# A change to a kernel

A Trainium2 kernel in raw Bass. Each change is traced through the code before it is run; then its result is given, and at the end why.

## The inputs

From the reference program:

~~~python
D_MODEL = 1024
BATCH = 1
SEQ = 512
DEPTH = 2
DEC_BATCH = 1
DEC_SEQ = 64
PAST_LEN = 256
CHUNK = 64
Q_BLOCK = 128
N_HEADS = 8
Q_LORA = 256
KV_LORA = 128
NOPE_DIM = 64
ROPE_DIM = 32
V_DIM = 64
QK_DIM = NOPE_DIM + ROPE_DIM
ATTN_W = N_HEADS * V_DIM
POOL_W = D_MODEL - ATTN_W
POOL_WINDOWS = (2, 4, 8, 16)
POOL_GROUPS = len(POOL_WINDOWS)
POOL_GC = POOL_W // POOL_GROUPS
POOL_HIST = max(POOL_WINDOWS) - 1
IN_W = Q_LORA + KV_LORA + ROPE_DIM + POOL_W
MIX_W = ATTN_W + POOL_W
D_FF = 128 * ((8 * D_MODEL // 3 + 127) // 128)
N_EXPERTS = 8
TOP_K = 2
D_EXPERT = D_FF // 2
N_DENSE = (DEPTH + 1) // 2
N_MOE = DEPTH // 2
ROPE_THETA = 10000.0
EPS = 1e-6
ATTN_SCALE = QK_DIM ** -0.5
NEG_INF = -1e30
kernel_name = 'hymba_mla_pool_stream_step'
~~~

## The kernel

This version passes the check below. Parts that the changes do not touch are left out, as marked.

~~~python
from contextlib import ExitStack
import concourse.bass as bass
from concourse import mybir
ALU = mybir.AluOpType
ACT = mybir.ActivationFunctionType
F32 = mybir.dt.float32
U32 = mybir.dt.uint32
F32R = mybir.dt.float32r
AX = mybir.AxisListType
P = 128
D = 1024
KD = D // P
T_P, T_S = 512, 64
T = T_P + T_S
HALF = T // 2
DEPTH = 2
PAST = 256
CHUNK = 64
NH = 8
Q_LORA, KV_LORA = 256, 128
NOPE, ROPE, VD = 64, 32, 64
QK = NOPE + ROPE
LAT = Q_LORA + KV_LORA + ROPE
POOL_G = 4
HIST = 15
N_EXP = 8
F_EXP = 1408
KF = F_EXP // P
W_GU = (512, 512, 384)
W_DN = 512
GRP_T = 3
GRP = GRP_T * P
MAX_OVER = 2
# ... lines 34 to 39 stand in the diff
NORM_N = T // NORM_T
N_DENSE_PARTS = 2
# ... lines 42 to 44 left out
TILES = [(t * P, min(P, T - t * P)) for t in range((T + P - 1) // P)]
KEYS = T_P + PAST + T_S
KTILES = [(t * P, min(P, KEYS - t * P)) for t in range((KEYS + P - 1) // P)]
NT, NKT = len(TILES), len(KTILES)
EXT = HIST + T_P + HIST + T_S
S_AT = HIST + T_P
SLOTS = 5
SLOT = 2 * KF * P
# ... lines 53 to 59 left out
S_BUF, P_BUF = 3, 2
# ... lines 61 to 87 left out
for kind, _ in EVENTS:
# ... lines 89 to 95 left out
def build(nc, d, o):
    with ExitStack() as ctx:
        def sb(name, shape, dt=F32):
            return ctx.enter_context(nc.sbuf_tensor(name, shape, dt))
        def sem(name):
            return ctx.enter_context(nc.semaphore(name))
        PS = ctx.enter_context(nc.psum_tensor("PS", [P, 8, 512], F32))
        big = sb("big", [P, SLOTS * SLOT + KD * T])
        ring = big[:, 0:SLOTS * SLOT].rearrange("p (s n) -> p s n", s=SLOTS)
        x = sb("x", [P, KD, T])
        hT = big[:, SLOTS * SLOT:].rearrange("p (k t) -> p k t", k=KD)
# ... lines 107 to 113 left out
        ident = sb("ident", [P, P])
        ones = sb("ones", [P, P])
        eps = sb("eps", [P, 1])
        cs = sb("cs", [P, 2, NT, ROPE])
        ptab = sb("ptab", [P, POOL_G, 16])
        gmix = sb("gmix", [P, DEPTH, 2, KD])
        glat = sb("glat", [P, DEPTH, 3])
# ... lines 121 to 127 stand in the diff
        topi = sb("topi", [P, NT, 8], U32)
        topf = sb("topf", [P, NT, 8])
# ... lines 130 to 142 stand in the diff
        tab = sb("tab", [P, 16], U32)
# ... lines 144 to 149 stand in the diff
        mixer_only = ctx.enter_context(ExitStack())
        def msb(name, shape, dt=F32):
            return mixer_only.enter_context(nc.sbuf_tensor(name, shape, dt))
        work = msb("work", [P, NH * (T + KEYS) + NKT * 512])
# ... lines 154 to 159 stand in the diff
        uE = msb("uE", [P, POOL_G, EXT])
        win = msb("win", [P, 2, EXT])
        rstd = msb("rstd", [P, T])
# ... lines 163 to 193 left out
        hg_hi = sb("hg_hi", [P, KD, GRP], F32R)
        hg_lo = sb("hg_lo", [P, KD, GRP], F32R)
        mt_hi = sb("mt_hi", [P, KF, GRP], F32R)
        mt_lo = sb("mt_lo", [P, KF, GRP], F32R)
        expert_ring = big[:, 0:MOE_SLOTS * MOE_SLOT].rearrange("p (s n) -> p s n", s=MOE_SLOTS)
        rest = big[:, MOE_SLOTS * MOE_SLOT:]
# ... lines 200 to 206 stand in the diff
        const_in, x_in = sem("const_in"), sem("x_in")
        past_in = sem("past_in")
        out_sem = sem("stored")
        slot_full = [sem(f"slot_full{i}") for i in range(SLOTS)]
        expert_full = [sem(f"expert_full{i}") for i in range(MOE_SLOTS)]
        setup = sem("setup")
        gains_set = sem("gains_set")
        silu_c = sem("silu_c")
        ada_done, row_done, modT_done, mod_done, amod_done = sem("ada_done"), sem("row_done"), sem("modT_done"), sem("mod_done"), sem("amod_done")
        lat_in, mod_in = [sem("lat_in0"), sem("lat_in1")], sem("mod_in")
        c_in, c_cleared, wpool_in = sem("c_in"), sem("c_cleared"), sem("wpool_in")
# ... lines 218 to 220 left out
        h_prompt, h_sample = sem("h_prompt"), sem("h_sample")
# ... lines 222 to 227 left out
        v_copied = sem("v_copied")
        s_done, max_done, exp_done, pT_done, pT_copied, pv_done, o_scaled, o_T, o_copied = (
            sem("s_done"), sem("max_done"), sem("exp_done"), sem("pT_done"), sem("pT_copied"), sem("pv_done"), sem("o_scaled"),
            sem("o_T"), sem("o_copied"))
        mask_in = sem("mask_in")
        y_done, x_done = sem("y_done"), sem("x_done")
        silu_done, mid_done, acc_done = (
            sem("silu_done"), sem("mid_done"), sem("acc_done"))
        h_split_hi, h_split_lo, dw_split_hi, dw_split_lo, mid_split_hi, mid_split_lo, dense_unit = (
            sem("h_split_hi"), sem("h_split_lo"), sem("dw_split_hi"), sem("dw_split_lo"), sem("mid_split_hi"), sem("mid_split_lo"),
# ... lines 238 to 247 stand in the diff
            sem("gsilu"), sem("gmid"), sem("m_T"), sem("m_hi"), sem("m_lo"), sem("y_copied"), sem("y_stored"))
        back_in, weighed, back_T, added = [sem(f"back_in{t}") for t in range(NT)], sem("weighed"), sem("back_T"), sem("added")
        act_chain, dve_chain, pool_chain = sem("act_chain"), sem("dve_chain"), sem("pool_chain")
# ... lines 251 to 257 stand in the diff
            if u < 2 * KF:
                return u // 2, u % 2 * D, D
# ... lines 260 to 268 stand in the diff
                self.eng, self.s, self.n = eng, s, 0
            def step(self, ins):
                ins.then_inc(self.s, 1)
                self.n += 1
            def sync(self):
                self.eng.wait_ge(self.s, self.n)
        @block.sync
        def _(sp):
# ... lines 277 to 304 left out
            def store_caches(l):
# ... lines 306 to 312 left out
                sp.dma_start(o["pool"][l, :, :, 0, :], uE[:, :, S_AT - HIST:S_AT]).then_inc(out_sem, 16)
                sp.dma_start(o["pool"][l, :, :, 1, :], uE[:, :, EXT - HIST:EXT]).then_inc(out_sem, 16)
            sp.dma_start(cT[:], d["c"]).then_inc(c_in, 16)
            sp.dma_start(ident[:], d["ident"]).then_inc(c_in, 16)
            for n in range(SLOTS):
                fill_ada(n)
            for dst, src in ((bada, "b_ada"), (gmix, "g_norm")):
                sp.dma_start(dst[:], d[src]).then_inc(mod_in, 16)
            sp.dma_start(x[:], d["x"]).then_inc(x_in, 16)
            for n in range(SLOTS, 2 * ADA_PARTS):
# ... lines 323 to 330 stand in the diff
                for j in range(2):
                    sp.dma_start(grow[:, l, j, :], d["g_rope"][l, j].partition_broadcast(P)).then_inc(const_in, 16)
# ... lines 333 to 338 left out
            sp.dma_start(work[QK:QKM, 0:NH * (T + KEYS)], d["chunk_mask"]).then_inc(mask_in, 16)
# ... lines 340 to 353 left out
            sp.wait_ge(out_sem, 16 * 6)
# ... lines 355 to 357 left out
            sp.dma_start(work[QK:QKM, 0:NH * (T + KEYS)], d["chunk_mask"]).then_inc(mask_in, 16)
            sp.dma_start(wpool[:], d["w_pool"][1]).then_inc(wpool_in, 16)
            sp.wait_ge(d_done, 4)
            sp.dma_start(uE[:, :, S_AT:S_AT + HIST], d["hist"][1]).then_inc(past_in, 16)
            store_caches(1)
            for j in range(4):
                fill(f"o{j}", 1, d["w_o"][1, j], 2 * D)
# ... lines 365 to 370 stand in the diff
                a, w = UNIT_AT[u], UNIT_COLS[u]
                if isinstance(e, int):
                    src = d["e_w"][e, a * P:(a + w) * P].rearrange("(p n) -> p n", p=P)
                else:
# ... lines 375 to 395 stand in the diff
                with sp.If(n_over > j):
                    e = sp.value_load(tab[0:1, 10 + j:11 + j], min_val=0, max_val=N_EXP - 1)
                    for u in range(UNITS_G):
                        expert_unit(e, u, (N_EXP + j) * UNITS_G + u - MOE_SLOTS + 1)
            for u in range(2):
                expert_unit(0, u, n_over * UNITS_G + N_EXP * UNITS_G + u - MOE_SLOTS + 1)
            for t, (at, n) in enumerate(TILES):
                sp.wait_ge(added, t + 1)
                sp.dma_start(o["y"][:, :, at:at + n], x[:, :, at:at + n]).then_inc(out_sem, 16)
            sp.wait_ge(out_sem, 16 * (6 * DEPTH + NT))
        @block.tensor
        def _(pe):
# ... lines 408 to 448 left out
            def mixer(l):
                def latents(t):
# ... lines 451 to 455 left out
                    for k in range(KD):
                        kind = f"t{k // 4}"
# ... lines 458 to 616 left out
            def ffn(l):
# ... lines 618 to 631 left out
                for e in range(N_DENSE_PARTS):
                    for u in range(2 if e == 0 else 0, DENSE_UNITS):
                        g = e * DENSE_UNITS + u
                        pe.wait_ge(dw_split_lo, g + 1)
                        if u < 2 * KF:
# ... lines 637 to 639 left out
                            bank, ks, n, a_hi, a_lo = 4 * (c % 2) + 2 * w, range(KD), KD, h_hi, h_lo
                        else:
# ... lines 642 to 651 left out
                            bank, ks, n, a_hi, a_lo = 2 * (m % 4), (range(6, KF) if j else range(6)), KF, mid_hi, mid_lo
                        for h in range(2):
                            for q, k in enumerate(ks):
# ... lines 655 to 689 stand in the diff
            def group(i):
                n = pe.value_load(tab[0:1, bass.ds(i, 1)], min_val=1, max_val=GRP_T)
# ... lines 692 to 696 left out
                for u, (w, c, j) in enumerate(EXPERT_UNITS):
                    if u in PAIR_AT:
                        q = PAIR_AT[u]
                        pe.wait_ge(gmid, i * 3 + q // 2 + 1)
                        pe.wait_ge(*((m_lo, i * N_TURNS + q) if q else (g_lo, (i + 1) * GRP_T)))
                    if u in ROWS_AT:
                        if ROWS_AT[u] == 0:
                            pe.wait_ge(m_lo, (i + 1) * N_TURNS)
                        turn_group(i + 1, ROWS_AT[u])
# ... lines 706 to 711 stand in the diff
                        if j == 0:
                            pe.wait_ge(gmid if c else gsilu, i * 3 + 3)
                        if c == 0:
                            pe.wait_ge(m_lo, i * N_TURNS + 2 * j + 2)
                    rows, cols = unit_rows(u)
# ... lines 717 to 733 left out
                    for t in range(GRP_T - 1, 0, -1):
                        with pe.If(n > t):
                            body(t)
                    body(0).then_inc(unit_done, 1)
# ... lines 738 to 744 stand in the diff
                        group(r * (N_EXP // 2) + q)
                n_over = pe.value_load(tab[0:1, 12:13], min_val=0, max_val=MAX_OVER)
# ... lines 747 to 775 left out
        def _(act):
# ... lines 777 to 795 left out
            def squares(n):
                act.activation(idle[:], eps[:], ACT.Sqrt)
                for m in range(KD):
# ... lines 799 to 804 left out
                    act.activation(sqx[:, m % 2, :] if m else rstd[:], x[:, m, :], ACT.Square).then_inc(squared, 1)
                    if n == 1 and 3 <= m < 6:
# ... lines 807 to 812 stand in the diff
                    squares(n)
                act.wait_ge(ms_done, n + 1)
                act.activation(rms[:, 0, :], PS[0:NORM_T, 6, 0:NORM_N], ACT.Sqrt, bias=eps[0:NORM_T, :], scale=1.0 / D).then_inc(rms_done, 1)
                act.wait_ge(mod_done, 6 * l + 3 * which + 2)
                act.wait_ge(amod_done, n + 1)
                for k in range(KD):
                    act.wait_ge(hn_done, KD * n + k + 1)
                    act.activation(hT[:, k, 0:T_P], hT[:, k, 0:T_P], ACT.Identity, bias=mod[:, l, 24 * which + k, 0:1],
                                   scale=amod[:, l, which, k, 0:1]).then_inc(h_prompt, 1)
# ... lines 822 to 837 left out
            def mixer(l):
# ... lines 839 to 865 left out
                for j in range(QKT):
                    n = TILES[j][1] if j < NT else KTILES[j - NT][1]
                    b0 = Q_BANK[j % 2]
# ... lines 869 to 924 left out
            def heads_out(l, j):
                at, n = TILES[j] if j < NT else KTILES[j - NT]
                dst = (qT if j < NT else kT)[0:QK, :, at:at + n]
                for h in range(2):
                    act.wait_ge(qk_T, 2 * (QKT * l + j) + h + 1)
                    src = PS[0:QK, 4 + (2 * j + h) % 2, :].rearrange("p (b t) -> p b t", b=4)[:, :, 0:n]
                    act.activation(dst[:, 4 * h:4 * h + 4, :], src, ACT.Copy,
                                   scale=g96[:, l, (0 if j < NT else 1):(1 if j < NT else 2)]).then_inc(qk_copied, 1)
            def ffn(l):
                for e in range(N_DENSE_PARTS):
                    for u in range(DENSE_UNITS):
# ... lines 936 to 940 left out
                        if u < 2 * KF and u % 2 == 1:
                            c, b0 = u // 2, 4 * (u // 2 % 2)
# ... lines 943 to 947 left out
                        if 2 <= u <= 2 * KF and u % 2 == 0:
                            c = u // 2 - 1
                            act.wait_ge(mid_done, e * KF + c + 1)
                            act.copy(mid_hi[:, c, :], mid[:, c % 2, :]).then_inc(mid_split_hi, 1)
# ... lines 952 to 955 left out
            def split_unit(i, u):
                i, u = i + u // UNITS_G, u % UNITS_G
                act.wait_ge(expert_full[u % MOE_SLOTS], (i * (UNITS_G // MOE_SLOTS) + u // MOE_SLOTS + 1) * 16)
                if not isinstance(i, int) or i or u >= 3:
# ... lines 960 to 968 stand in the diff
                    with act.If(n > 1):
                        for a in after:
                            act.wait_ge(*a)
                        op(GRP_T).then_inc(s, 1)
# ... lines 973 to 976 left out
                for u in range(UNITS_G):
# ... lines 978 to 983 left out
                    if u < 12 and u % 4 == 2:
                        c = u // 4
                        cols = W_GU[c]
                        left = [[(y_stored, (i + 1) * 16)], [], [(m_T, i * N_TURNS + 2)]][c]
                        wide(lambda q: act.activation(mg[:, c % 2, 0:q, 0:cols], PS[:, 0:q, 0:cols], ACT.Silu),
                             gsilu, *left, (unit_done, i * UNITS_G + u))
                    if u == 17:
# ... lines 991 to 1009 stand in the diff
                        group(r * (N_EXP // 2) + q)
                n_over = act.value_load(tab[0:1, 12:13], min_val=0, max_val=MAX_OVER)
# ... lines 1012 to 1031 left out
        def _(dve):
# ... lines 1033 to 1100 left out
            def mixer(l):
# ... lines 1102 to 1131 left out
                for j in range(QKT):
# ... lines 1133 to 1149 left out
                    if j < NT:
                        for g in range(2):
                            src = PS[0:n, b0 + g, 0:384].rearrange("p (h c) -> p h c", h=4)
# ... lines 1153 to 1172 left out
                def copy_probs(u):
# ... lines 1174 to 1178 left out
                    src, dst = PS[:, S_BUF + u % P_BUF, :], probT[:, u % P_BUF, :]
# ... lines 1180 to 1207 left out
                for m in range(KD):
                    dve.wait_ge(y_done, KD * l + m + 1)
                    add_gated(2 * (m % 3), l, m, 16, x_done)
                    if m:
# ... lines 1212 to 1220 stand in the diff
                chain.step(dve.tensor_tensor(logit[0:T_S, 4, :], v[0:T_S, 4, :], br[0:T_S, :], ALU.add))
                chain.sync()
# ... lines 1223 to 1229 left out
                dve.tensor_tensor(tw[:, :, 0:1], top[:, :, 1:2], top[:, :, 0:1], ALU.subtract).then_inc(tw_done, 1)
                chain.sync()
                each = lambda a: a.unsqueeze(1).to_broadcast([P, NT, N_EXP])
# ... lines 1233 to 1244 stand in the diff
                chain.sync()
                big = over[:, 2, :]
# ... lines 1247 to 1282 left out
                dve.tensor_copy(tab[:, 0:14], tabf[:, 0:14]).then_inc(tab_ready, 1)
                dve.wait_ge(top_done, 1)
                chain.step(dve.tensor_scalar(tw[:, :, 2:3], tw[:, :, 1:2], 1.0, None, ALU.add))
                chain.sync()
# ... lines 1287 to 1303 stand in the diff
                def wide(op, s, *after):
                    with dve.If(n > 1):
                        for a in after:
                            dve.wait_ge(*a)
                        op(GRP_T).then_inc(s, 1)
# ... lines 1309 to 1312 left out
                for u in range(UNITS_G):
# ... lines 1314 to 1321 left out
                                                         ALU.subtract), m_lo, (m_hi, i * N_TURNS + PAIR_AT[u] + 1))
                    if u in ROWS_AT:
# ... lines 1324 to 1336 stand in the diff
                n_over = dve.value_load(tab[0:1, 12:13], min_val=0, max_val=MAX_OVER)
                with dve.If(n_over > 0):
# ... lines 1339 to 1341 left out
                for t, (at, n) in enumerate(TILES):
                    for j in range(2):
                        dve.tensor_scalar(weigh[0:n, t, j, 0:n], ident[0:n, 0:n], tw[0:n, t, 3 - j:4 - j], None, ALU.mult).then_inc(weighed, 1)
# ... lines 1345 to 1355 left out
            def ffn(l):
# ... lines 1357 to 1361 left out
                for e in range(N_DENSE_PARTS):
                    for u in range(DENSE_UNITS):
# ... lines 1364 to 1366 left out
                        if turned:
                            c, b0 = u // 2 - 1, 4 * ((u // 2 - 1) % 2)
# ... lines 1369 to 1384 left out
                dve.memset(uE[:, :, 0:HIST], 0.0).then_inc(setup, 1)
# ... lines 1386 to 1391 stand in the diff
            modulation(0)
            for m in range(KD):
                sum_squares(0, m)
            modulation(1)
            for l in range(DEPTH):
                norm(2 * l)
                if l == 0:
                    dve.wait_ge(const_in, 16 * CONSTS)
# ... lines 1400 to 1406 left out
        def _(pool):
# ... lines 1408 to 1425 left out
            def windows(l):
                pool.wait_ge(setup, l + 1)
                pool.wait_ge(past_in, 64 * (l + 1))
                for b in range(POOL_G):
# ... lines 1430 to 1432 left out
                    src = uE[:, b, :]
                    for i in range(b + 1):
                        dst = win[:, (b + b - i) % 2, :]
# ... lines 1436 to 1439 left out
                        src = dst
                    pool.tensor_tensor(src[:, HIST:HIST + 16], src[:, HIST:HIST + 16], ptab[:, b, :], ALU.mult).then_inc(win_done, 1)
            def rope_keys(l):
                for j in range(NKT):
                    n = KTILES[j][1]
                    jj = j + NT
                    pool.wait_ge(qk_T, 2 * (QKT * l + jj - 1))
# ... lines 1447 to 1455 stand in the diff
                    pool.wait_ge(const_in, 16 * CONSTS)
                tables(l)
# ... lines 1458 to 1482 stand in the diff
                n = gather(i + 1)
                dst = y_dst.rearrange("(g t p) n -> g p t n", t=GRP_T, p=P)[bass.ds(i, 1)].rearrange("a p t n -> (a p) t n")
                with pool.If(n > 1):
                    pool.wait_ge(y_copied, i * 2 + 4)
                    pool.dma_start(dst, yg).then_inc(y_stored, 16)
                with pool.Else():
                    pool.wait_ge(y_copied, i * 2 + 4)
                    pool.dma_start(dst[:, 0:1, :], yg[:, 0:1, :]).then_inc(y_stored, 16)
            groups = pool.value_load(tab[0:1, 13:14], min_val=N_EXP, max_val=N_EXP + MAX_OVER)
            pool.wait_ge(y_stored, (groups + 1) * 16)
# ... lines 1493 to 1499 left out
def constants():
    import numpy as np
    inv = (1.0 / (10000.0 ** (np.arange(0, ROPE, 2, dtype=np.float32) / np.float32(ROPE)))).astype(np.float32)
    pos = np.concatenate([np.arange(T_P), PAST + np.arange(T_S), np.zeros(NT * P - T)]).astype(np.float32)
    ang = (pos[:, None] * inv[None, :]).astype(np.float32).astype(np.float64)
    c, s = np.cos(ang), np.sin(ang)
    cs = np.stack([np.concatenate([c, c], 1), np.concatenate([-s, s], 1)]).astype(np.float32)
    cs = cs.reshape(2, NT, P, ROPE).transpose(2, 0, 1, 3)
    ptab = np.ones((P, POOL_G, 16), np.float32)
# ... lines 1509 to 1511 left out
    iota8 = np.tile(np.arange(N_EXP, dtype=np.float32), (P, 1))
    p = np.arange(P)
    before = (p[:, None] < p[None, :]).astype(np.float32)
    e = np.arange(N_EXP)
    econst = np.tile(np.stack([e, GRP * e, N_EXP - 1 - e]).astype(np.float32), (P, 1, 1))
    tok_id = (np.arange(NT)[None, :] * P + p[:, None]).astype(np.float32)
    chunk = np.arange(T_P) // CHUNK
    at = 2 * np.arange(MASKS)[:, None]
    mask_q, mask_k = np.zeros((MASKS, T)), np.zeros((MASKS, KEYS))
# ... lines 1521 to 1527 stand in the diff
    from concourse.bass_utils import run_bass_kernel_spmd
    a = {k: np.asarray(v) for k, v in inp.items()}
    cols = lambda v: v.reshape(-1, v.shape[-1] // P, P)
    x = np.concatenate([a["x_prompt"][0], a["x_sample"][0]], 0)
# ... lines 1532 to 1558 left out
    arrays = {
        "x": x.T.reshape(KD, P, T).transpose(1, 0, 2),
        "c": c.T.reshape(KD, P, 2).transpose(1, 0, 2),
        "ada": a["w_ada"].reshape(DEPTH, ADA_PARTS, 2, P, 6, D).transpose(0, 4, 1, 3, 2, 5).reshape(ADA_JOBS, ADA_PARTS, P, -1),
        "b_ada": cols(a["b_ada"]).transpose(2, 0, 1),
        "g_norm": np.stack([cols(a["g_mix"]), cols(a["g_ffn"])], 1).transpose(3, 0, 1, 2),
        "g_lat": np.concatenate([cols(a["g_q_lat"]), cols(a["g_kv_lat"])], 1).transpose(2, 0, 1),
# ... lines 1566 to 1572 stand in the diff
        "hist": a["state_pool"][:, 0].reshape(DEPTH, HIST, POOL_G, P).transpose(0, 3, 2, 1),
        "w_t0": w_lat[:, :, 0:4].reshape(DEPTH, P, -1),
        "w_t1": w_lat[:, :, 4:8].reshape(DEPTH, P, -1),
# ... lines 1576 to 1598 left out
~~~

## The check

Each version is built for the chip and then run in the instruction-level simulator with its race detector on. The run must end, and the outputs must be finite and agree with the reference within bounds. A version can fail by a data race, a semaphore race, a deadlock, NaN or inf, wrong values, a read of memory that it has not written, or a refusal by the build. The simulator fills memory that was never written with NaN and refuses most reads of bytes that still belong to an earlier tile.

## Change 1, to the kernel above

~~~diff
--- before.py
+++ after.py
@@ -34,6 +34,7 @@
 N_LIST = N_EXP + MAX_OVER + 1
 MOE_SLOTS = 6
 MOE_SLOT = 2048
+V_END = 2 * 3 * MOE_SLOT
 N_TURNS = (KF + 1) // 2
 DENSE_UNITS = 2 * KF + 2 * KD
 NORM_T = 96
@@ -121,7 +122,6 @@
         g96 = sb("g96", [QK, DEPTH, 2])
         grow = sb("grow", [P, DEPTH, 2, ROPE])
         pscale = sb("pscale", [P, DEPTH, POOL_G])
-        wr = sb("wr", [P, KD, N_EXP])
         br = sb("br", [P, N_EXP])
         logit = sb("logit", [P, NT, N_EXP])
         top = sb("top", [P, NT, 8])
@@ -130,13 +130,12 @@
         iota8 = sb("iota8", [P, N_EXP])
         tw = sb("tw", [P, NT, 4])
         oh = sb("oh", [P, 2, NT, N_EXP])
-        picked = sb("picked", [P, NT, N_EXP])
+        picked = sb("picked", [P, NT + 1, N_EXP])
         rank = sb("rank", [P, NT + 1, N_EXP])
         over = sb("over", [P, 6, N_EXP])
         pos_e = sb("pos_e", [P, 2, NT, N_EXP])
         pos_f = sb("pos_f", [P, 2, NT])
         pos = sb("pos", [P, 2, NT], U32)
-        lists = sb("lists", [N_LIST * GRP_T, P])
         slot_tok = sb("slot_tok", [P, N_LIST * GRP_T], U32)
         group_tok = sb("group_tok", [P, GRP_T], U32)
         tabf = sb("tabf", [P, 16])
@@ -144,6 +143,10 @@
         before = sb("before", [P, P])
         econst = sb("econst", [P, 3, N_EXP])
         tok_id = sb("tok_id", [P, NT])
+        tok_u = sb("tok_u", [P, NT], U32)
+        fold = sb("fold", [P, N_EXP])
+        iota = sb("iota", [P, P])
+        place0 = sb("place0", [P, NT])
         qtab = sb("qtab", [P, 2, NT, ROPE])
         ktab = sb("ktab", [P, 2, NT, ROPE])
         zeros = sb("zeros", [P, D // 8])
@@ -154,6 +157,8 @@
         qT = work[0:QKM, 0:NH * T].rearrange("p (h t) -> p h t", h=NH)
         kT = work[0:QKM, NH * T:NH * (T + KEYS)].rearrange("p (h t) -> p h t", h=NH)
         V = work[:, NH * (T + KEYS):].rearrange("p (t n) -> p t n", t=NKT)
+        wr = work[:, V_END:V_END + KD * 32].rearrange("p (k n) -> p k n", k=KD)
+        found0 = work[:, V_END + KD * 32:V_END + KD * 32 + GRP_T * NT * P].rearrange("p (g t n) -> p g t n", g=GRP_T, t=NT)
         w_lat = work[:, NH * (T + KEYS):NH * (T + KEYS) + KD * LAT]
         qlT = msb("qlT", [P, 2, T])
         ckvT = msb("ckvT", [P, KEYS])
@@ -200,7 +205,7 @@
         mg = rest[:, 0:GRP_T * D].rearrange("p (b t n) -> p b t n", b=2, t=GRP_T)
         yg = rest[:, 0:GRP_T * D].rearrange("p (t n) -> p t n", t=GRP_T)
         hg = rest[:, GRP_T * D:2 * GRP_T * D].rearrange("p (t n) -> p t n", t=GRP_T)
-        h_rows = big[:, SLOTS * SLOT - 2 * D:SLOTS * SLOT].rearrange("p (t n) -> p t n", t=2)
+        h_rows = big[:, SLOTS * SLOT - NT * D:SLOTS * SLOT].rearrange("p (t n) -> p t n", t=NT)
         back = big[:, 2 * MOE_SLOT:2 * MOE_SLOT + 2 * NT * P + 8 * D]
         weigh = back[:, 0:2 * NT * P].rearrange("p (t k n) -> p t k n", t=NT, k=2)
         found = back[:, 2 * NT * P:].rearrange("p (t k n) -> p t k n", t=4, k=2)
@@ -238,10 +243,11 @@
             sem("dense_unit"))
         lg_done, top_done, tw_done, picked_done, rank_done, pos_done, tab_ready = (
             sem("lg_done"), sem("top_done"), sem("tw_done"), sem("picked_done"), sem("rank_done"), sem("pos_done"), sem("tab_ready"))
-        rows_T, rows_copied, scattered, list_in, list_T, list_done = (
-            sem("rows_T"), sem("rows_copied"), sem("scattered"), sem("list_in"), sem("list_T"), sem("list_done"))
-        rows_stored = [sem("rows_stored0"), sem("rows_stored1")]
-        zero_set, y_cleared = sem("zero_set"), sem("y_cleared")
+        rows_T, rows_copied, rows_stored, scattered, list_in = (
+            sem("rows_T"), sem("rows_copied"), sem("rows_stored"), sem("scattered"), sem("list_in"))
+        wr_in, lg_copied, found0_done, list0_done, tok0_done = (
+            sem("wr_in"), sem("lg_copied"), sem("found0_done"), sem("list0_done"), sem("tok0_done"))
+        zero_set, y_cleared, first_in = sem("zero_set"), sem("y_cleared"), [sem(f"first_in{t}") for t in range(GRP_T)]
         gathered, gtok_done, g_T, g_hi, g_lo = sem("gathered"), sem("gtok_done"), sem("g_T"), sem("g_hi"), sem("g_lo")
         hi_done, lo_done, unit_done = sem("hi_done"), sem("lo_done"), sem("unit_done")
         gsilu, gmid, m_T, m_hi, m_lo, y_copied, y_stored = (
@@ -251,7 +257,7 @@
         PARTS = N_DENSE_PARTS
         row_dst = nc.dram_tensor("h_rows", (T, D), F32, kind="Internal").ap()
         y_dst = nc.dram_tensor("y_slots", ((N_LIST - 1) * GRP, D), F32, kind="Internal").ap()
-        list_dst = nc.dram_tensor("slot_list", (N_LIST * GRP, 1), F32, kind="Internal").ap()
+        list_dst = nc.dram_tensor("slot_list", (N_LIST * GRP, 1), U32, kind="Internal").ap()
         def dense_buffers(g):
             return (dw3_hi, dw3_lo) if g == 2 else (dw_hi[:, g % 2, :], dw_lo[:, g % 2, :])
         def dense_half(u):
@@ -260,9 +266,10 @@
             m, j = (u - 2 * KF) // 2, u % 2
             return KF + m // 2, (m % 2) * KF * P + j * 6 * P, (KF - 6 if j else 6) * P
         ROUNDS = [0, 1, 2, 2 + N_DENSE_PARTS, 3 + N_DENSE_PARTS]
+        ROW_BANK, FIRST_BANK = (4, 2, 6, 4, 2), (6, 4, 6)
         U_BANK, Q_BANK, O_BANK, POOL_BANK = 6, (2, 0), (5, 6), (1, 2, 0, 7)
         QKT = NT + NKT
-        CONSTS = 17
+        CONSTS = 19
         block = ctx.enter_context(nc.Block())
         class Chain:
             def __init__(self, eng, s):
@@ -323,8 +330,8 @@
                 fill_ada(n)
             for q in range(2):
                 sp.dma_start(w_lat[:, 4 * LAT * q:4 * LAT * (q + 1)], d[f"w_t{q}"][0]).then_inc(lat_in[q], 16)
-            for dst, src in ((cs, "cs"), (ptab, "ptab"), (glat, "g_lat"), (pscale, "pool_scale"), (wr, "w_router"), (iota8, "iota8"),
-                             (before, "before"), (econst, "econst"), (tok_id, "tok_id")):
+            for dst, src in ((cs, "cs"), (ptab, "ptab"), (glat, "g_lat"), (pscale, "pool_scale"), (iota8, "iota8"), (before, "before"),
+                             (econst, "econst"), (tok_id, "tok_id"), (tok_u, "tok_u"), (fold, "fold"), (iota, "iota")):
                 sp.dma_start(dst[:], d[src]).then_inc(const_in, 16)
             for l in range(DEPTH):
                 sp.dma_start(g96[0:NOPE, l, :], d["g_nope"][l]).then_inc(const_in, 16)
@@ -365,6 +372,8 @@
             sp.wait_ge(zero_set, 2)
             sp.dma_start(y_dst.rearrange("(p g) (h n) -> p (g h) n", p=P, h=8),
                          zeros[:].unsqueeze(1).to_broadcast([P, 8 * (N_LIST - 1) * GRP_T, D // 8])).then_inc(y_cleared, 16)
+            sp.wait_ge(y_done, KD + 1)
+            sp.dma_start(wr, d["w_router"]).then_inc(wr_in, 16)
             def expert_unit(e, u, split):
                 if split is not None:
                     sp.wait_ge(lo_done, split)
@@ -375,21 +384,22 @@
                     src = d["e_w"][bass.ds(e, 1), a * P:(a + w) * P].rearrange("a (p n) -> (a p) n", p=P)
                 sp.dma_start(expert_ring[:, u % MOE_SLOTS, 0:w], src).then_inc(expert_full[u % MOE_SLOTS], 16)
             for u in range(MOE_SLOTS):
-                if u == MOE_SLOTS - 1:
+                if u == 4:
                     for t, (at, n) in enumerate(TILES):
                         sp.wait_ge(rows_copied, t + 1)
-                        sp.dma_start(row_dst[at:at + n, :], h_rows[0:n, t % 2, :]).then_inc(rows_stored[t % 2], 16)
-                    for j in range(2):
-                        sp.wait_ge(rows_stored[j], 16 * len(range(j, NT, 2)))
+                        sp.dma_start(row_dst[at:at + n, :], h_rows[0:n, t, :]).then_inc(rows_stored, 16)
+                    sp.wait_ge(rows_stored, 16 * NT)
                 for s_ in range(u * MOE_SLOT // SLOT, ((u + 1) * MOE_SLOT - 1) // SLOT + 1):
                     sp.wait_ge(*released(*[(k, n) for k, n, r in CHUNKS if r == s_][-1]))
                 expert_unit(0, u, None)
-            sp.wait_ge(scattered, 16 * 2 * NT)
-            sp.dma_start(lists[:], list_dst.rearrange("(g p) o -> g (p o)", p=P)).then_inc(list_in, 16)
             for e in range(N_EXP):
                 for u in range(UNITS_G):
                     if e or u >= MOE_SLOTS:
                         expert_unit(e, u, e * UNITS_G + u - MOE_SLOTS + 1)
+                    if e == 0 and u == 9:
+                        sp.wait_ge(scattered, 16 * 2 * NT)
+                        sp.dma_start(slot_tok[:], list_dst.rearrange("(g p) o -> p (g o)", p=P),
+                                     allow_slow_non_contiguous=True).then_inc(list_in, 16)
             sp.wait_ge(tab_ready, 1)
             n_over = sp.value_load(tab[0:1, 12:13], min_val=0, max_val=MAX_OVER)
             for j in range(MAX_OVER):
@@ -655,35 +665,61 @@
                                 mm = products(g, bank, h, q, k, a_hi, a_lo, n)
                         mm.then_inc(dense_unit, 1)
             def turn_rows():
-                pe.wait_ge(h_prompt, KD * (2 * DEPTH))
-                pe.wait_ge(h_sample, KD * (2 * DEPTH))
+                def turn_row(t, k):
+                    at, n = TILES[t]
+                    b = ROW_BANK[t]
+                    return pe.transpose(PS[0:n, b + k // 4, (k % 4) * P:(k % 4 + 1) * P], hT[:, k, at:at + n], ident[:])
+                def row_tile(t):
+                    if t >= 3:
+                        pe.wait_ge(rows_copied, t - 2)
+                    for k in range(KD):
+                        mm = turn_row(t, k)
+                    mm.then_inc(rows_T, 1)
+                def list_tile(g):
+                    pe.wait_ge(found0_done, g + 1)
+                    if g == 2:
+                        pe.wait_ge(tok0_done, 1)
+                    for t in range(NT):
+                        mm = pe.matmul(PS[:, g % 2, 0:1], found0[:, g, t, :], tok_id[:, t:t + 1], start=(t == 0), stop=(t == NT - 1))
+                    mm.then_inc(list0_done, 1)
+                pe.wait_ge(wr_in, 16)
+                for k in range(KD):
+                    pe.wait_ge(h_prompt, KD * (2 * DEPTH - 1) + k + 1)
+                    pe.wait_ge(h_sample, KD * (2 * DEPTH - 1) + k + 1)
+                    c = 32 * (k % 4)
+                    for h in range(2):
+                        mm = pe.matmul(PS[c:c + 32, h, 0:HALF], wr[:, k, :], hT[:, k, h * HALF:(h + 1) * HALF], start=(k < 4), stop=(k >= 4))
+                    if k == KD - 1:
+                        mm.then_inc(lg_done, 1)
+                    for t in range(2):
+                        mm = turn_row(t, k)
+                        if k == KD - 1:
+                            mm.then_inc(rows_T, 1)
+                pe.wait_ge(lg_copied, 2)
                 for t, (at, n) in enumerate(TILES):
-                    for k in range(KD):
-                        mm = pe.matmul(PS[0:n, 0, t * N_EXP:(t + 1) * N_EXP], hT[:, k, at:at + n], wr[:, k, :],
-                                       start=(k == 0), stop=(k == KD - 1))
+                    mm = pe.matmul(PS[0:n, 0, t * N_EXP:(t + 1) * N_EXP], rstd[:, at:at + n], fold[:], start=True, stop=True)
                 mm.then_inc(lg_done, 1)
-                for t, (at, n) in enumerate(TILES):
-                    if t >= 2:
-                        pe.wait_ge(rows_copied, t - 1)
-                    for k in range(KD):
-                        mm = pe.transpose(PS[0:n, 2 + 2 * (t % 2) + k // 4, (k % 4) * P:(k % 4 + 1) * P], hT[:, k, at:at + n], ident[:])
-                    mm.then_inc(rows_T, 1)
+                row_tile(2)
                 pe.wait_ge(picked_done, 1)
-                for t in range(NT):
-                    cols = PS[:, 1, t * N_EXP:(t + 1) * N_EXP]
-                    mm = pe.matmul(cols, before[:], picked[:, t, :], start=True, stop=(t == 0))
-                    for q in range(t):
-                        mm = pe.matmul(cols, ones[:], picked[:, q, :], start=False, stop=(q == t - 1))
-                for t in range(NT):
-                    mm = pe.matmul(PS[:, 1, NT * N_EXP:(NT + 1) * N_EXP], ones[:], picked[:, t, :], start=(t == 0), stop=(t == NT - 1))
+                flat = picked[:].rearrange("p t e -> p (t e)")
+                for q in range(NT + 1):
+                    mm = pe.matmul(PS[:, 1, q * N_EXP:(NT + 1) * N_EXP], ones[:] if q else before[:], flat[:, 0:(NT + 1 - q) * N_EXP],
+                                   start=(q == 0), stop=(q == NT))
                 mm.then_inc(rank_done, 1)
-                pe.wait_ge(list_in, 16)
-                nl = N_LIST * GRP_T
-                pe.transpose(PS[:, 1, 128:128 + nl], lists[:], ident[0:nl, 0:nl]).then_inc(list_T, 1)
+                row_tile(3)
+                row_tile(4)
+                for g in range(GRP_T):
+                    list_tile(g)
+            def turn_first(t):
+                pe.wait_ge(first_in[t], 16)
+                if t == 2:
+                    pe.wait_ge(g_lo, 1)
+                for k in range(KD):
+                    mm = pe.transpose(PS[:, FIRST_BANK[t] + k // 4, (k % 4) * P:(k % 4 + 1) * P], hg[:, t, k * P:(k + 1) * P], ident[:])
+                mm.then_inc(g_T, 1)
             def turn_group(i, t):
-                pe.wait_ge(gathered, (i + 1) * 16 * GRP_T)
-                if t or not isinstance(i, int) or i:
-                    pe.wait_ge(g_lo, i * GRP_T + t)
+                pe.wait_ge(gathered, i * 16 * GRP_T)
+                pe.wait_ge(g_lo, i * GRP_T + t)
                 for k in range(KD):
                     mm = pe.transpose(PS[:, 6 + k // 4, (k % 4) * P:(k % 4 + 1) * P], hg[:, t, k * P:(k + 1) * P], ident[:])
                 mm.then_inc(g_T, 1)
@@ -706,6 +742,8 @@
                     pe.wait_ge(lo_done, i * UNITS_G + u + 1)
                     if w == "g" and j == 0:
                         pe.wait_ge(*((gsilu, i * 3 + c) if c else (y_copied, i * 2 + 1)))
+                    if u == 2:
+                        pe.wait_ge(g_lo, (i + 1) * GRP_T)
                     if w == "u" and j == 0:
                         pe.wait_ge(*((gmid, i * 3 + c) if c else (y_copied, i * 2 + 2)))
                     if w == "d":
@@ -738,7 +776,7 @@
             def experts():
                 turn_rows()
                 for t in range(GRP_T):
-                    turn_group(0, t)
+                    turn_first(t)
                 pe.wait_ge(tab_ready, 1)
                 with pe.Fori(0, 2) as r:
                     for q in range(N_EXP // 2):
@@ -807,6 +845,8 @@
                         if m == 3:
                             act.wait_ge(out_sem, 16 * 6)
                         split_dense(m - 3)
+                    if n == 3 and m >= 6:
+                        split_unit(0, m - 6)
             def norm(n):
                 l, which = n // 2, n % 2
                 if which == 1:
@@ -960,9 +1000,9 @@
                     act.wait_ge(unit_done, i * UNITS_G + u - 2)
                 w = UNIT_COLS[u]
                 act.copy(w_hi[:, u % 3, 0:w], expert_ring[:, u % MOE_SLOTS, 0:w]).then_inc(hi_done, 1)
-            def turned_group(i, t):
+            def turned_group(i, t, bank=6):
                 act.wait_ge(g_T, i * GRP_T + t + 1)
-                act.copy(hg_hi[:, :, t * P:(t + 1) * P], PS[:, 6:8, :].rearrange("p b (k t) -> p (b k) t", k=4)).then_inc(g_hi, 1)
+                act.copy(hg_hi[:, :, t * P:(t + 1) * P], PS[:, bank:bank + 2, :].rearrange("p b (k t) -> p (b k) t", k=4)).then_inc(g_hi, 1)
             def group(i):
                 n = act.value_load(tab[0:1, bass.ds(i, 1)], min_val=1, max_val=GRP_T)
                 def wide(op, s, *after):
@@ -991,19 +1031,17 @@
                         for c in range(2):
                             wide(lambda q: act.copy(yg[:, 0:q, c * W_DN:(c + 1) * W_DN], PS[:, 3 * c:3 * c + q, :]), y_copied, (unit_done, i * UNITS_G + 17 + c))
             def experts():
-                for u in range(2):
-                    split_unit(0, u)
+                act.wait_ge(lg_done, 1)
+                act.copy(rstd[:, 0:HALF], PS[:, 0, 0:HALF]).then_inc(lg_copied, 1)
                 for t, (at, n) in enumerate(TILES):
                     act.wait_ge(rows_T, t + 1)
-                    if t >= 2:
-                        act.wait_ge(rows_stored[t % 2], 16 * (t // 2))
-                    b0 = 2 + 2 * (t % 2)
-                    act.copy(h_rows[0:n, t % 2, :].rearrange("p (b n) -> p b n", b=2), PS[0:n, b0:b0 + 2, :]).then_inc(rows_copied, 1)
-                    if t == 2:
-                        act.wait_ge(tw_done, 1)
-                        act.activation(tw[:, :, 1:2], tw[:, :, 0:1], ACT.Exp).then_inc(top_done, 1)
+                    b0 = ROW_BANK[t]
+                    act.copy(h_rows[0:n, t, :].rearrange("p (b n) -> p b n", b=2), PS[0:n, b0:b0 + 2, :]).then_inc(rows_copied, 1)
+                act.wait_ge(tw_done, 1)
+                act.activation(tw[:, :, 1:2], tw[:, :, 0:1], ACT.Exp).then_inc(top_done, 1)
+                act.wait_ge(out_sem, 16 * 6 * DEPTH)
                 for t in range(GRP_T):
-                    turned_group(0, t)
+                    turned_group(0, t, FIRST_BANK[t])
                 act.wait_ge(tab_ready, 1)
                 with act.Fori(0, 2) as r:
                     for q in range(N_EXP // 2):
@@ -1212,9 +1250,13 @@
                         sum_squares(2 * l + 1, m - 1)
                     if l == 0 and 4 <= m < 7:
                         split_dense(m - 4)
+                    if l == 1 and m == KD - 1:
+                        split_unit(0, 0)
                 sum_squares(2 * l + 1, KD - 1)
             def route():
                 dve.wait_ge(lg_done, 1)
+                dve.tensor_copy(rstd[:, HALF:T], PS[:, 1, 0:HALF]).then_inc(lg_copied, 1)
+                dve.wait_ge(lg_done, 2)
                 v = PS[:, 0, 0:NT * N_EXP].rearrange("p (t e) -> p t e", t=NT)
                 brb = br[:].unsqueeze(1).to_broadcast([P, 4, N_EXP])
                 chain.step(dve.tensor_tensor(logit[:, 0:4, :], v[:, 0:4, :], brb, ALU.add))
@@ -1233,12 +1275,22 @@
                 for k in range(2):
                     chain.step(dve.tensor_tensor(oh[:, k], topf[:, :, k:k + 1].to_broadcast([P, NT, N_EXP]), each(iota8[:]), ALU.is_equal))
                 chain.sync()
-                chain.step(dve.tensor_tensor(picked[:], oh[:, 0], oh[:, 1], ALU.add))
+                chain.step(dve.tensor_tensor(picked[:, 0:NT, :], oh[:, 0], oh[:, 1], ALU.add))
                 chain.sync()
                 dve.memset(picked[T_S:P, NT - 1, :], 0.0).then_inc(picked_done, 1)
                 dve.wait_ge(rank_done, 1)
                 chain.step(dve.tensor_copy(rank[:].rearrange("p t e -> p (t e)"), PS[:, 1, 0:(NT + 1) * N_EXP]))
                 chain.sync()
+                chain.step(dve.scalar_tensor_tensor(out=place0[:], in0=rank[:, 0:NT, 0], scalar=1.0, in1=picked[:, 0:NT, 0], op0=ALU.add, op1=ALU.mult))
+                chain.sync()
+                def first_token(g):
+                    dve.wait_ge(list0_done, g + 1)
+                    dve.tensor_copy(group_tok[:, g:g + 1], PS[:, g % 2, 0:1]).then_inc(tok0_done, 1)
+                for g in range(GRP_T):
+                    dve.scalar_tensor_tensor(out=found0[:, g], in0=place0[:].unsqueeze(2).to_broadcast([P, NT, P]), scalar=-float(g * P),
+                                             in1=iota[:].unsqueeze(1).to_broadcast([P, NT, P]), op0=ALU.add, op1=ALU.is_equal).then_inc(found0_done, 1)
+                for g in range(GRP_T):
+                    first_token(g)
                 cnt = rank[:, NT, :]
                 for j in range(4):
                     chain.step(dve.tensor_scalar(over[:, j, :], cnt, float((j + 1) * P), None, ALU.is_gt))
@@ -1287,17 +1339,15 @@
                 chain.step(dve.reciprocal(tw[:, :, 3:4], tw[:, :, 2:3]))
                 chain.sync()
                 chain.step(dve.tensor_tensor(tw[:, :, 2:3], tw[:, :, 1:2], tw[:, :, 3:4], ALU.mult))
-                dve.wait_ge(list_T, 1)
-                dve.tensor_copy(slot_tok[:], PS[:, 1, 128:128 + N_LIST * GRP_T]).then_inc(list_done, 1)
             def split_unit(i, u):
                 i, u = i + u // UNITS_G, u % UNITS_G
                 dve.wait_ge(hi_done, i * UNITS_G + u + 1)
                 w = UNIT_COLS[u]
                 dve.tensor_tensor(w_lo[:, u % 3, 0:w], expert_ring[:, u % MOE_SLOTS, 0:w], w_hi[:, u % 3, 0:w].bitcast(F32),
                                   ALU.subtract).then_inc(lo_done, 1)
-            def turned_group(i, t):
+            def turned_group(i, t, bank=6):
                 dve.wait_ge(g_hi, i * GRP_T + t + 1)
-                dve.tensor_tensor(hg_lo[:, :, t * P:(t + 1) * P], PS[:, 6:8, :].rearrange("p b (k t) -> p (b k) t", k=4),
+                dve.tensor_tensor(hg_lo[:, :, t * P:(t + 1) * P], PS[:, bank:bank + 2, :].rearrange("p b (k t) -> p (b k) t", k=4),
                                   hg_hi[:, :, t * P:(t + 1) * P].bitcast(F32), ALU.subtract).then_inc(g_lo, 1)
             def group(i):
                 n = dve.value_load(tab[0:1, bass.ds(i, 1)], min_val=1, max_val=GRP_T)
@@ -1324,13 +1374,13 @@
                         turned_group(i + 1, ROWS_AT[u])
                     split_unit(i, u + 2)
             def experts():
-                for u in range(2):
-                    split_unit(0, u)
+                split_unit(0, 1)
                 route()
+                dve.wait_ge(out_sem, 16 * 6 * DEPTH)
                 dve.memset(tabf[:, 14:16], 0.0).then_inc(y_copied, 2)
                 dve.wait_ge(tab_ready, 1)
                 for t in range(GRP_T):
-                    turned_group(0, t)
+                    turned_group(0, t, FIRST_BANK[t])
                 with dve.Fori(0, 2) as r:
                     for q in range(N_EXP // 2):
                         group(r * (N_EXP // 2) + q)
@@ -1386,6 +1436,7 @@
             dve.memset(scT[:], 0.0).then_inc(c_cleared, 1)
             dve.memset(ones[:], 1.0).then_inc(acc_done, 1)
             dve.memset(logit[:], 0.0).then_inc(dense_unit, 2)
+            dve.memset(picked[:, NT, :], 0.0)
             dve.memset(uE[:, :, 0:HIST], 0.0)
             dve.memset(eps[:], EPS).then_inc(setup, 1)
             dve.wait_ge(mod_in, 32)
@@ -1447,9 +1498,9 @@
                     rows = tok[0:n, jj % 2, :].rearrange("p (h c) -> p h c", h=NH)
                     pool.tensor_copy(rows[:, :, NOPE:QK], kr[0:n, j:j + 1, :].to_broadcast([n, NH, ROPE])).then_inc(krc_done, 1)
             pool.memset(zeros[:], 0.0).then_inc(zero_set, 1)
-            pool.memset(lists[:], 0.0).then_inc(zero_set, 1)
+            pool.memset(slot_tok[:], 0).then_inc(zero_set, 1)
             pool.wait_ge(zero_set, 2)
-            pool.dma_start(list_dst.rearrange("(g p) o -> g (p o)", p=P), lists[:]).then_inc(y_stored, 16)
+            pool.dma_start(list_dst.rearrange("(p g) o -> p (g o)", p=P), slot_tok[:]).then_inc(y_stored, 16)
             for l in range(DEPTH):
                 norm(2 * l)
                 if l == 0:
@@ -1458,25 +1509,26 @@
                 rope_keys(l)
                 windows(l)
                 norm(2 * l + 1)
+            pool.wait_ge(rows_T, NT)
+            pool.wait_ge(rows_stored, 16 * NT)
+            for t in range(GRP_T):
+                pool.wait_ge(tok0_done, t + 1)
+                pool.indirect_dma_start(hg[:, t, :], None, row_dst, bass.IndirectOffsetOnAxis(group_tok[:, t:t + 1], 0)).then_inc(first_in[t], 16)
             pool.wait_ge(y_cleared, 16)
             pool.wait_ge(y_stored, 16)
             pool.wait_ge(pos_done, 1)
             for k in range(2):
                 for t, (at, n) in enumerate(TILES):
-                    pool.indirect_dma_start(list_dst, bass.IndirectOffsetOnAxis(pos[0:n, k, t:t + 1], 0), tok_id[0:n, t:t + 1],
+                    pool.indirect_dma_start(list_dst, bass.IndirectOffsetOnAxis(pos[0:n, k, t:t + 1], 0), tok_u[0:n, t:t + 1],
                                             None).then_inc(scattered, 16)
             def gather(i):
                 pool.tensor_copy(group_tok[:], slot_tok[:, bass.ds(i * GRP_T, GRP_T)]).then_inc(gtok_done, 1)
-                pool.wait_ge(gtok_done, i + 1)
-                n = None if isinstance(i, int) else pool.value_load(tab[0:1, bass.ds(i - 1, 1)], min_val=1, max_val=GRP_T)
+                pool.wait_ge(gtok_done, i)
+                n = pool.value_load(tab[0:1, bass.ds(i - 1, 1)], min_val=1, max_val=GRP_T)
                 for t in range(GRP_T):
                     pool.indirect_dma_start(hg[:, t, :], None, row_dst, bass.IndirectOffsetOnAxis(group_tok[:, t:t + 1], 0)).then_inc(gathered, 16)
                 return n
-            pool.wait_ge(list_done, 1)
-            for j in range(2):
-                pool.wait_ge(rows_stored[j], 16 * len(range(j, NT, 2)))
-            pool.wait_ge(rows_T, NT)
-            gather(0)
+            pool.wait_ge(list_in, 16)
             pool.wait_ge(tab_ready, 1)
             with pool.Fori(0, pool.value_load(tab[0:1, 13:14], min_val=N_EXP, max_val=N_EXP + MAX_OVER)) as i:
                 pool.wait_ge(g_T, (i + 1) * GRP_T)
@@ -1521,7 +1573,7 @@
     mask_q[:, :T_P] = chunk == at
     mask_k[:, :T_P] = np.where(chunk == at + 1, NEG, 0.0)
     mask = np.concatenate([np.tile(mask_q, NH), np.tile(mask_k, NH)], 1).astype(np.float32)
-    return {"chunk_mask": mask, "before": before, "econst": econst, "tok_id": tok_id, "ident": np.eye(P, dtype=np.float32), "cs": np.ascontiguousarray(cs), "ptab": ptab, "iota8": iota8}
+    return {"chunk_mask": mask, "before": before, "econst": econst, "tok_id": tok_id, "tok_u": tok_id.astype(np.uint32), "fold": (p[:, None] % 32 == e[None, :]).astype(np.float32), "iota": np.tile(p[None, :] + 1.0, (P, 1)).astype(np.float32), "ident": np.eye(P, dtype=np.float32), "cs": np.ascontiguousarray(cs), "ptab": ptab, "iota8": iota8}
 def kernel(**inp):
     import numpy as np
     import concourse.bacc as bacc
@@ -1566,7 +1618,7 @@
         "g_nope": np.stack([a["g_qn_nope"], a["g_kn_nope"]], -1),
         "g_rope": np.stack([a["g_qn_rope"], a["g_kn_rope"]], 1),
         "pool_scale": cols(a["pool_scale"]).transpose(2, 0, 1),
-        "w_router": a["w_router"][0].reshape(KD, P, N_EXP).transpose(1, 0, 2),
+        "w_router": np.pad(a["w_router"][0].reshape(KD, P, N_EXP).transpose(1, 0, 2), ((0, 0), (0, 0), (0, 32 - N_EXP))),
         "b_router": a["b_router"][0],
         "krope": a["cache_krope"].reshape(DEPTH, 2, P, ROPE),
         "ckv": a["cache_ckv"][:, 0].transpose(0, 2, 1),
~~~

### Trace

1. Hunks in order.
 - `V_END = 12288`, a word offset in `work`.
 - `wr` leaves its own tensor. `picked` gains a sixth row, `lists` goes, and `tok_u`, `fold`, `iota`, `place0` arrive.
 - `wr` and `found0` become views of `work`. `h_rows` grows from 2 to 5 tiles.
 - Semaphores: `rows_stored` becomes one; `wr_in`, `lg_copied`, `found0_done`, `list0_done`, `tok0_done`, `first_in[3]` are new; `list_T`, `list_done` go. `list_dst` becomes U32.
 - `ROW_BANK`, `FIRST_BANK`; `CONSTS` goes 17 to 19.
 - SP: constants, router load, row stores at u == 4, list load at e 0, u 9.
 - PE: router in column tiles, fold, one rank chain, list matmuls, `turn_first`, a `g_lo` wait at u == 2.
 - ACT and DVE: early `split_unit`, logit copies, `out_sem` waits, bank argument.
 - DVE: `place0`, `found0`, `first_token`, and a memset of `picked[:, NT, :]`.
 - Pool: `slot_tok` zeroing, first gathers, `tok_u` scatter, `gather` counts.
 - Host: new constants, router padded to 32 columns.

2. Constants. The old list has 9 entries, the new one 11 (minus `wr`, plus `tok_u`, `fold`, `iota`), so 17 + 2 = 19. PE reads `fold` after `lg_copied` 2 and `tok_id` after `found0_done`. Both are raised by DVE, which waited `const_in`. `tok_u` is uint32 on the host. How the DRAM inputs get their dtypes stands in left-out lines, so that stays open.

3. Overlay. `work` has 8·1408 + 7·512 = 14848 words and V starts at 11264. `wr` is 12288..12544, `found0` 12544..14464, inside V. Can V still be read when `wr` lands? `sp.wait_ge(y_done, KD + 1)` is layer 1's first output projection, after all P·V products, and PE completes matmuls in order. `found0` is written later still. Later owners: `w_hi` and `w_lo` are 6144 words each, and `V_END` equals their sum. Their declarations are left out. `hg_hi`, if next, covers `wr` and `found0`, but it is written after `g_T`, and `turn_first` follows the last `list_tile` on PE.

4. Early splits. ACT at n = 3, m = 6 splits unit 0, at m = 7 unit 1. DVE at l = 1, m = 7 waits `hi_done` 1. Is there a cycle? By then DVE has issued `add_gated` for m = 7, so ACT's `x_done` needs are met, and `sum_squares(6)` needs only ACT's square of 6. ACT waits `expert_full[0]`; SP fills it after ring slot 0 is released by PE, and the last projection needs neither split. Then ACT squares m = 7 and DVE's last sum runs. No cycle. The data under `w_hi` (qT, kT, V tiles 0 and 1) is dead by the same projection order. Where the projection's own operand lies is left out.

5. Ring. `h_rows` is 14080 - 5120 = 8960..14080. Units 0..3 end at 8192; unit 4 is 8192..10240 and overlaps. `if u == 4` waits `rows_stored` 80, all five stores in full. ACT's copies into ring slots 3 and 4 come after `lg_done`, hence after every `w_o` read.

6. Router. k = 0..3 open quadrants 0..3 of banks 0 and 1 with start, k = 4..7 add. The Trainium skill on PSUM says `first_mm` clears per bank and written quadrant, so the four groups keep apart. Transposes meanwhile go to banks 4, 5 and 2, 3. The waits reach 24 + 8 = 32. The last projections used 2/3, 0/1 and 4/5, read by DVE before the norm can finish. Whether the norm reads a broadcast from banks 0..5 for each k is left out; `rstd` is an SBUF tensor.

7. Copies into `rstd`: ACT fills 0..287 from bank 0, DVE 288..575 from bank 1. All h tiles exist at `lg_done` 1, so `rstd` has no reader. PE waits for both. `fold` has ones at p % 32 == e, which sums the four partials; padded columns give written zeros. Each fold matmul starts and stops alone on its own 8 columns. DVE reads after `lg_done` 2, tile 4 only on 64 partitions.

8. Rank. q = 0 writes columns 0:48 with `before`. q = 1 adds `ones` times tiles 0..4 at 8:48, and q = 5 adds tile 0 at 40:48. Tile 3 gets before·p3 + p2 + p1 + p0; column block 5 gets the total over all five. Its q = 0 input is the zero row, memset early on DVE ahead of `picked_done`.

9. First list. `place0` is (rank + 1)·picked. The three `found0` compares test place - 128g against 1..128. Rank 0 hits slot 0, rank 200 hits g 1 slot 72 (201 - 128 = 73 = iota[72]); unpicked gives 0, -128, -256 and never matches. Empty slots give token 0, as does the zeroed list. The chain sync separates `place0` from its readers; `found0[:, g]` and both broadcasts are [P, 5, 128], all at partition 0.
 Banks: g 0 in bank 0 after the logits are read; g 1 in bank 1 after `rank` is copied; g 2 in bank 0 again, guarded by `tok0_done` 1.

10. Row tiles. Tile 2 goes to 6/7, tile 3 to 4/5 after `rows_copied` 1, tile 4 to 2/3 after 2. ACT copies tiles in order and only then waits `tw_done`, so PE is not held. `turn_first(0)` uses 6/7: Pool's gather waited `rows_stored` 80, so all `rows_copied` passed. t = 1 uses 4/5 the same way; t = 2 waits `g_lo` 1.

11. Gather destination. `hg` is 15360..18432, over hT 14080..18688. `pool.wait_ge(rows_T, NT)` covers all hT reads, the router's included. `mg` at 12288 covers `h_rows`, and is written only after PE unit work that follows those gathers.

12. Group 0. Gate products use banks 0..2; `y_copied` from DVE after the route orders bank 0. Up products use 3..5, which meet `turn_first(1)` in 4/5; `if u == 2: pe.wait_ge(g_lo, (i + 1) * GRP_T)` closes that, ACT's read preceding DVE's through `g_hi`.

13. Counts. `gather(1)` makes `gtok_done` 1 and waits 1; `gathered` reaches 48, and `turn_group(1, t)` waits 48 and `g_lo` 3 + t. `group_tok` is rewritten after `g_T` 3, so the first gathers have landed. `slot_tok` is reloaded after `scattered` 160, behind Pool's `y_stored` 16, so its zero store has been read. Does SP stall? Unit 9 needs `lo_done` 4, which needs unit 0 done, which needs no list. The list shape 4224 = 128·33 fits both views; the strided load is about 264 elements per engine, far below the 65,535 descriptors the Trainium skill's DMA page allows.

14. `out_sem` 192 is the twelve cache stores, all issued by SP before this point, and both engines wait for it before writing `hg_hi` and `hg_lo`. Permanent tensors shrink: 768 bytes go, about 616 come.

15. Weighing. Nothing printed breaks. The riskiest new access is the first gather into `hg` over hT, closed by `pool.wait_ge(rows_T, NT)`. Open are the uint32 input's declaration, the order of the overlay's left-out tensors, and the norm's banks. The forecast is a pass.

Verdict before the run: it passes the check (chance of passing: 77 in 100).

### Result

The version passed the check. It also gave the right result on a Trainium2 chip.

## Why change 1 passed

A near version failed with a data race:

~~~text
PsumBankConflict: PSUM bank conflict (core 0): Activation READ(PS) and the earlier DVE READ(PS) both use PSUM bank 2, partitions 0-31, and nothing orders them: the earlier instruction is DVE instruction #851 and engine Activation is only synchronized with DVE instructions through #850.
Prior Instruction I-16979 : DVE TensorTensor wait:S[g_hi]>=3 out=[dt.float32r@hg_lo_set+256:[[3072, 128], [384, 8], [1, 128]]] in=[dt.float32@PS_set+1024:[[4096, 128], [1, 1024]], dt.float32@hg_hi_set+256:[[3072, 128], [384, 8], [1, 128]]] op=AluOpType.subtract  update:S[g_lo]++1
[cut]
~~~

From that version to this one (the hunks that bear on the fault; 5 others are left out):

~~~diff
--- before.py
+++ after.py
@@ -266,5 +267,5 @@
             return KF + m // 2, (m % 2) * KF * P + j * 6 * P, (KF - 6 if j else 6) * P
         ROUNDS = [0, 1, 2, 2 + N_DENSE_PARTS, 3 + N_DENSE_PARTS]
-        ROW_BANK, FIRST_BANK = (4, 2, 6, 4, 2), (4, 6, 2)
+        ROW_BANK, FIRST_BANK = (4, 2, 6, 4, 2), (6, 4, 6)
         U_BANK, Q_BANK, O_BANK, POOL_BANK = 6, (2, 0), (5, 6), (1, 2, 0, 7)
         QKT = NT + NKT
@@ -709,4 +713,6 @@
             def turn_first(t):
                 pe.wait_ge(first_in[t], 16)
+                if t == 2:
+                    pe.wait_ge(g_lo, 1)
                 for k in range(KD):
                     mm = pe.transpose(PS[:, FIRST_BANK[t] + k // 4, (k % 4) * P:(k % 4 + 1) * P], hg[:, t, k * P:(k + 1) * P], ident[:])
~~~

The easiest place to break was the bank choice for the first group's turned tiles. By the printed reads, group 0's gate chunk uses banks 0 to 2: ACT's Silu reads `PS[:, 0:q, 0:cols]`, with q = 3 when n > 1, after only two units are done. PE's `if u == 2: pe.wait_ge(g_lo, (i + 1) * GRP_T)` comes later, so it cannot order that read behind DVE's third subtraction.

The near version had `FIRST_BANK` `(4, 6, 2)`. Its message names DVE's subtraction with `wait:S[g_hi]>=3`, input `PS_set+1024` (bank 2) and output `hg_lo_set+256`, which is tile 2. The ACT read of bank 2 is not printed; it is likely that Silu.

Here `(6, 4, 6)` keeps every first tile out of banks 0 to 2. Reuse of 6/7 is ordered by `if t == 2: pe.wait_ge(g_lo, 1)`. Tile 1 in 4/5 meets the up products, and there the u == 2 wait does suffice. Later turns wait `g_lo, i * GRP_T + t`. The rule is the PSUM page's: two different engines on one bank and quadrant must be ordered, reads against reads included. The message enforces the same rule.

The trace in hindsight. The forecast was right. Steps 10 and 12 decided it: 6/7 with `g_lo` 1, gate in 0..2, 4/5 behind the u == 2 wait. Step 15 named the gather over hT as riskiest and not the bank choice.

Step 2, "Both are raised by DVE": one of the two `lg_copied` increments is ACT's; a wait of 2 still needs DVE's. Step 11, "`mg` at 12288 covers `h_rows`": it overlaps only 12288..14080 of 8960..14080. Step 4, "The data under `w_hi` (qT, kT, V tiles 0 and 1)": those are 12288 words and `w_hi` has 6144, so they can only lie under `w_hi` and `w_lo` together; the same projection order would cover both.

Steps 3 and 4 guessed the left-out order of `w_hi`, `w_lo` and `hg_hi`; steps 2 and 6 left the uint32 declaration and the norm's banks open. The check and the chip run both came out right, so none of these did harm.

To carry over. When a prologue places tiles in PSUM banks that the main loop also uses, check the last reader of each tile, on each engine, against the loop's first access to that bank, and check that the guarding wait comes before that access.
